# A change to a kernel

A Trainium2 kernel in raw Bass. Each change is traced through the code before it is run; then its result is given, and at the end why.

## The inputs

From the reference program:

~~~python
D_MODEL = 1024
BATCH = 1
SEQ = 256
DEPTH = 1
DEC_BATCH = 8
DEC_SEQ = 4
PAST_LEN = 2048
PAGE_SIZE = 128
LRU_WIDTH = D_MODEL
LRU_HEADS = 16
LRU_HEAD_DIM = LRU_WIDTH // LRU_HEADS
CONV_WIDTH = 4
LRU_C = 8.0
POOL_WIDTH = D_MODEL
POOL_WINDOWS = (2, 4, 8, 16)
POOL_GROUPS = len(POOL_WINDOWS)
POOL_GROUP_DIM = POOL_WIDTH // POOL_GROUPS
POOL_BUF = max(POOL_WINDOWS) - 1
N_EXPERTS = 32
TOP_K = 4
D_EXPERT = D_MODEL
SWIGLU_LIMIT = 7.0
SWIGLU_ALPHA = 1.702
PLE_DIM = 256
EPS = 1e-6
IN_COLS = LRU_WIDTH + POOL_WIDTH + 2 * D_MODEL
kernel_name = "hybrid_rglru_pool_moe_decode_step"
~~~

The reference program's inputs, by name, type and shape:

~~~text
x_prompt: float32 [1, 256, 1024]
x_sample: float32 [8, 4, 1024]
p_prompt: float32 [1, 1, 256, 256]
p_sample: float32 [1, 8, 4, 256]
state_lru_h: float32 [1, 8, 1024]
state_conv: float32 [1, 8, 3, 1024]
state_pool: float32 [1, 8, 15, 1024]
g_mix: float32 [1, 1024]
w_in: float32 [1, 1024, 4096]
conv_w: float32 [1, 4, 1024]
conv_b: float32 [1, 1024]
w_rg_a: float32 [1, 16, 64, 64]
b_rg_a: float32 [1, 1024]
w_rg_x: float32 [1, 16, 64, 64]
b_rg_x: float32 [1, 1024]
lru_lambda: float32 [1, 1024]
pool_w: float32 [1, 4, 256, 256]
pool_scale: float32 [1, 1024]
w_proj_a: float32 [1, 1024, 1024]
w_proj_b: float32 [1, 1024, 1024]
w_out: float32 [1, 1024, 1024]
g_moe: float32 [1, 1024]
w_router: float32 [1, 1024, 32]
b_router: float32 [1, 32]
w_gate_up: float32 [1, 32, 1024, 2048]
b_gate_up: float32 [1, 32, 2048]
w_down: float32 [1, 32, 1024, 1024]
b_down: float32 [1, 32, 1024]
g_ple: float32 [1, 1024]
w_ple_gate: float32 [1, 1024, 1024]
w_ple: float32 [1, 256, 1024]
g_ple_post: float32 [1, 1024]
g_final: float32 [1024]
~~~

## The kernel

This version passes the check below. Parts that the changes do not touch are left out, as marked.

~~~python
from contextlib import ExitStack
import concourse.bass as bass
from concourse import mybir
ALU = mybir.AluOpType
ACT = mybir.ActivationFunctionType
AX = mybir.AxisListType
F32 = mybir.dt.float32
BF16 = mybir.dt.bfloat16
I32 = mybir.dt.int32
U32 = mybir.dt.uint32
P = 128
D = 1024
KC = D // P
SEQ = 256
DB, DS = 8, 4
NTOK = SEQ + DB * DS
# ... lines 17 to 19 left out
CONV = 4
PB = 15
PG = 4
WIN = [2, 4, 8, 16]
HIST = DB * (PB + 1 + CONV - 1)
SQUARE = 32
HIST_PAD = P + SQUARE
PLE = 256
EPS = 1e-6
NE = 32
TOPK = 4
CAP = 64
PASSES = -(-NTOK // CAP)
NCH = NE * PASSES
LIMIT, ALPHA = 7.0, 1.702
XA_W = (CONV - 1) + SEQ + DB * (CONV - 1 + DS)
XC_W = XA_W - (CONV - 1)
XB_W = PB + SEQ + DB * (PB + DS)
SLOTS = 8
FRONT = [("in", 0, 0), ("in", 2, 1), ("in", 4, 2), ("in", 1, 3), ("in", 3, 4), ("in", 5, 5),
# ... lines 40 to 48 left out
PAIRS = NE // 2
QUADS = NE // 4
LATE_QUAD = 4
LAST = NE - 4
# ... lines 53 to 56 left out
TILES = [2, 0, 1]
# ... lines 58 to 62 left out
GU_PIECES, PIECES = KC // 2, KC // 2 + 2
# ... lines 64 to 66 left out
BIAS_PARTS = 3
BIAS_ROWS = BIAS_PARTS * NE
# ... lines 69 to 75 left out
    at = ring_turn(n) - SLOTS
# ... lines 77 to 79 left out
def front_pieces():
    uses, turn = [0] * SLOTS, {}
    for w, j, s in FRONT:
# ... lines 83 to 97 left out
    ring, at = [0, 1, 2, 7], [0]
# ... lines 99 to 110 left out
    at[0] = 1
# ... lines 112 to 152 left out
def hybrid_layer(nc, x_prompt, x_sample, p_prompt, p_sample, state_lru_h, state_conv, state_pool,
# ... lines 154 to 160 left out
    with ctx:
        def sb(name, shape, dt=F32):
            return ctx.enter_context(nc.sbuf_tensor(name, shape, dt))
        def sem(name):
            return ctx.enter_context(nc.semaphore(name))
# ... lines 166 to 169 left out
        work = sb("work", [P, 5, KC * NTOK])
        uT, ya, yb, ga, gb = (work[:, i, :].rearrange("p (c t) -> p c t", c=KC) for i in range(5))
        ident = sb("ident", [P, P])
        before = sb("before", [P, P], BF16)
# ... lines 174 to 183 left out
        wrouter = sb("wrouter", [P, KC, NE])
        brouter = sb("brouter", [P, NE])
# ... lines 186 to 188 left out
        expert_col = sb("expert_col", [P, NE + 1], BF16)
        hist = carve(KC * HIST_PAD).rearrange("p (c w) -> p c w", c=KC)
        hist_pool, hist_h, hist_conv = (hist[:, :, a:b] for a, b in
                                        ((0, DB * PB), (DB * PB, P), (P, HIST)))
# ... lines 193 to 197 left out
        h_tail = sb("h_tail", [P, KC, DB + 1])
# ... lines 199 to 201 left out
        inv_count = carve(PB)
# ... lines 203 to 205 left out
        logits = sb("logits", [P, TT, NE])
# ... lines 207 to 210 left out
        chosen = sb("chosen", [P, TT, NE])
        member = sb("member", [P, TT, NE], BF16)
        comb = sb("comb", [P, TT, NE])
# ... lines 214 to 216 left out
        passes_f = sb("passes_f", [P, 4])
        passes_i = sb("passes_i", [P, 2], I32)
        flat_u = u_tok[:].rearrange("p t d -> p (t d)")
        flat_x = x_tok[:].rearrange("p t d -> p (t d)")
        xc, r_, i_, a_ = (flat_u[:, k * 2 * XC_W:(k + 1) * 2 * XC_W].rearrange("p (c w) -> p c w", c=2)
# ... lines 222 to 230 stand in the diff
        square_x1 = flat_u[:, 2 * D:3 * D]
        W = KC * NTOK
        xg = flat_w[:, 0:2 * KC * CAP].rearrange("p (i c s) -> p c i s", i=2, c=KC)
        gate = flat_w[:, 1024:1536]
        up = flat_w[:, 1536:2048]
# ... lines 236 to 239 left out
        state_h = flat_w[64:64 + DB + 1, W:W + D]
# ... lines 241 to 269 left out
        landed = [sem(f"ring_landed{s}") for s in range(SLOTS)]
        filled = [sem(f"psum_filled{b}") for b in range(8)]
        emptied = [sem(f"psum_emptied{b}") for b in range(8)]
        x_landed = [sem(f"x_landed{t}") for t in range(TT)]
        extra_landed = [sem(f"extra_landed{x}") for x in range(EXTRAS)]
        h_kept = sem("h_kept")
        comb_ready = sem("comb_ready")
        piece_landed = [sem(f"piece_landed{i}") for i in range(SLOTS)]
# ... lines 278 to 283 stand in the diff
        gates_landed = sem("gates_landed")
        small_landed = sem("small_landed")
        consts_set = sem("consts_set")
        lam_abs = sem("lam_abs")
        lam_exp = sem("lam_exp")
        rstd_ready = sem("rstd_ready")
# ... lines 290 to 341 left out
        lam_set = sem("lam_set")
# ... lines 343 to 346 left out
        def tok(t):
            return slice(t * P, t * P + ROWS[t])
        def prompt_samples(buf, pad):
            return buf[:, pad:pad + SEQ], \
                buf[:, pad + SEQ:pad + SEQ + DB * (pad + DS)].rearrange("p (b w) -> p b w", b=DB)
        def quarter(q):
            rows = ring[:, tail_place(q // 2), :, :].rearrange("p a b -> p (a b)").rearrange("p (k c) -> p k c", k=4)
            return rows[:, 2 * (q % 2):2 * (q % 2) + 2, :]
# ... lines 355 to 370 left out
        def wait_expert_piece(eng, Q, i, q):
# ... lines 372 to 378 left out
            rows = whole_piece(s)
            return [rows[:, D * k:D * k + D] for k in range(4)]
        def own_quarter(q):
            return slice(32 * q, 32 * q + 32)
        def tile_columns(t, h):
            return slice(512 * h, 512 * h + 512) if t < TT - 1 else slice(0, QW)
# ... lines 385 to 430 left out
            def link(self, ins):
                self.need(self(ins))
        FRONT_IN = {"in": w_in[0], "a": w_proj_a[0], "b": w_proj_b[0], "out": w_out[0]}
# ... lines 434 to 436 left out
        def load_vectors(eng, part):
            for at, v in shares[part]:
                rows = v.rearrange("a (c p) -> (a c) p", p=P) if v is not conv_w \
                    else v.rearrange("a k (c p) -> (a k c) p", p=P)
                eng.dma_start(raw_vec[at:at + rows.shape[0], :], rows).then_inc(vec_landed[part], 16)
        block = ctx.enter_context(nc.Block())
        @block.sync
        def _(sp):
            def piece(dst_slot, src):
                return sp.dma_start(ring[:, dst_slot, :, :], src.rearrange("(k p) c -> p k c", p=P))
            def front_piece_used(w, j):
                bank, turn = turns[last_product(w, j)]
                sp.wait_ge(filled[bank], turn + 1)
            for t in range(2):
                sp.dma_start(x_tok[:, t, :], x_prompt[0, P * t:P * t + P, :]).then_inc(x_landed[t], 16)
            sp.dma_start(x_tok[0:32, 2, :], x_sample.rearrange("b t d -> (b t) d")).then_inc(x_landed[2], 16)
            def first_piece(k0, k1, c0):
                rows = FRONT_IN["in"][P * k0:P * k1, c0:c0 + 256].rearrange("(k p) c -> p k c", p=P)
                return sp.dma_start(ring[:, FRONT[0][2], k0:k1, c0:c0 + 256], rows)
            first_piece(0, KC // 2, 0).then_inc(first_landed[0], 16)
            first_piece(KC // 2, KC, 0).then_inc(first_landed[1], 16)
            first_piece(0, KC, 256).then_inc(landed[FRONT[0][2]], 16)
            holder = {FRONT[0][2]: FRONT[0][:2]}
            for w, j, s in FRONT[1:]:
                if (w, j) == ("in", 1):
                    for kind, wg in enumerate((w_rg_a, w_rg_x)):
                        heads = wg[0].rearrange("(c q) i j -> q i c j", q=2)
                        for q in range(2):
# ... lines 465 to 471 stand in the diff
                if s in holder:
                    front_piece_used(*holder[s])
                piece(s, FRONT_IN[w][:, 512 * j:512 * j + 512]).then_inc(landed[s], 16)
                holder[s] = (w, j)
            gu_rows = w_gate_up[0].rearrange("e k c -> (e k) c")
            dn_rows = w_down[0].rearrange("e k c -> (e k) c")
            def piece_used(i, q, quads):
                if q == GU_PIECES - 1 or q == PIECES - 1:
                    chunk_filled(sp, "up" if q < GU_PIECES else "out", quads * 2 + i // 2, i % 2)
                else:
                    sp.wait_ge(piece_used_up[q], quads * 4 + (i + 1))
# ... lines 483 to 486 left out
            def expert_piece(r, q, e):
                if q < GU_PIECES:
                    src = gu_rows[bass.ds(e * D + 2 * P * q, 2 * P), :].rearrange("(p k) c -> p (k c)", k=2)
                else:
                    src = dn_rows[bass.ds(e * D + 4 * P * (q - GU_PIECES), 4 * P), :] \
                        .rearrange("(p k) c -> p (k c)", k=4)
                sp.dma_start(whole_piece(r), src).then_inc(piece_landed[r], 16)
# ... lines 494 to 498 left out
            def piece_rows(n):
# ... lines 500 to 504 left out
                rows = 4 * P * (q - GU_PIECES)
                return w_down[0, e, rows:rows + 4 * P, :].rearrange("(p k) c -> p (k c)", k=4)
            def extra_rows(n, k, dst):
                sp.dma_start(dst, piece_rows(n)[:, D * k:D * k + dst.shape[1]]).then_inc(extra_landed[AHEAD[n]], 16)
            def extra_pieces():
                sp.wait_ge(bias_cast, BIAS_PARTS)
                sp.wait_ge(merged_ready, KC)
# ... lines 512 to 514 left out
                sp.wait_ge(h_kept, 1)
                extra_rows(SLOTS + 1, 0, flat_w[:, W:W + 2 * D])
            def extra_rest():
                sp.wait_ge(squares[1], TT + 1)
                extra_rows(SLOTS, 2, flat_u[:, 2 * D:3 * D])
                sp.wait_ge(comb_ready, 1)
# ... lines 521 to 533 left out
            wait_filled(sp, ("gate", 3, 3))
            wait_filled(sp, ("pool", PG - 1, 1))
            sp.wait_ge(h_scanned, PG)
            sp.wait_ge(mult_ready, PG)
            wait_read(sp, ("z", 15))
# ... lines 539 to 549 left out
            with sp.Fori(OPENING - 1, QUADS - 2) as quads:
                quad_pieces(quads, quads * 4 + 4)
            sp.wait_ge(passes_ready, 1)
            more = sp.value_load(passes_i[0:1, 1:2], min_val=0, max_val=PASSES - 1)
            with sp.If(more > 0):
                with sp.Fori(0, more) as c:
                    with sp.Fori(0, QUADS) as q4:
                        quad_pieces(c * QUADS + q4 + (QUADS - 2), q4 * 4)
            quad_pieces(more * QUADS + (QUADS - 2), LAST)
            for q in range(4):
                ring_place_used(more * QUADS + (QUADS - 1), q // 2)
                sp.dma_start(quarter(q), w_ple_gate[0][256 * q:256 * q + 256, :]
                             .rearrange("(k p) c -> p k c", p=P)).then_inc(t_landed, 16)
            for t in range(2):
                sp.wait_ge(y_ready, t + 1)
                sp.dma_start(y_prompt[0, P * t:P * t + P, :], y_tok[:, t, :]).then_inc(y_stored, 16)
            sp.wait_ge(y_ready, TT)
            for q in range(QUARTERS):
                sp.dma_start(y_sample.rearrange("b t d -> (b t) d")[:, QW * q:QW * q + QW],
                             y_tok[own_quarter(q), 2, 0:QW]).then_inc(y_stored, 16)
            sp.wait_ge(y_stored, 16 * (2 + QUARTERS))
        @block.gpsimd
        def _(pool):
            nc.gpsimd.memset(ident[:], 0.0).then_inc(pool_step, 1)
            nc.gpsimd.memset(before[:], 1.0).then_inc(pool_step, 1)
            pool.wait_ge(pool_step, 2)
            nc.gpsimd.affine_select(out=ident[:], in_=ident[:], compare_op=ALU.not_equal, fill=1.0, base=0,
# ... lines 577 to 581 left out
                           allow_small_or_imprecise_dtypes=True).then_inc(consts_set, 1)
            nc.gpsimd.iota(iota_slot[:], pattern=[[1, CAP]], base=1, channel_multiplier=0,
                           allow_small_or_imprecise_dtypes=True).then_inc(consts_set, 1)
            nc.gpsimd.iota(iota_pass[:], pattern=[[CAP, PASSES]], base=0, channel_multiplier=0,
                           allow_small_or_imprecise_dtypes=True).then_inc(consts_set, 1)
            load_vectors(pool, 2)
# ... lines 588 to 596 stand in the diff
            for t in range(2):
                pool.dma_start(p_tok[t], p_prompt[0, 0, P * t:P * t + P, :]).then_inc(p_landed, 16)
            pool.wait_ge(mixed_ready, PG)
            pool.dma_start(pool_sample[0, :, 0:PB - DS, :], state_pool[0, :, DS:PB, :]).then_inc(state_stored, 16)
            for t in range(2):
                pool.dma_start(x_tok[:, t, :], x_prompt[0, P * t:P * t + P, :]).then_inc(x_back, 16)
# ... lines 603 to 608 left out
            for i in range(BIAS_PARTS):
                pool.dma_start(bias[NE * i:NE * i + NE, 0:2 * D], b_gate_up[0]).then_inc(bias_landed, 16)
                pool.dma_start(bias[NE * i:NE * i + NE, 2 * D:3 * D], b_down[0]).then_inc(bias_landed, 16)
# ... lines 612 to 620 left out
            stores = [
# ... lines 622 to 624 left out
                (h_sample[0], state_h[1:1 + DB, :]),
            ]
            for b in range(DB):
                at = 16 + DS * b
                stores += [(conv_sample[0, b], state_z[at + 1:at + DS, 0, :]),
                           (pool_sample[0, b, PB - DS:PB, :], state_z[at:at + DS, 1, :])]
            for dst, src in stores:
                pool.dma_start(dst, src).then_inc(state_stored, 16)
# ... lines 633 to 645 left out
        def _(pe):
# ... lines 647 to 651 left out
            def turn_block(bank, col, src, rows, width=P):
                return pe.transpose(ps[0:width, bank, col:col + rows], src, ident[0:rows, 0:rows])
# ... lines 654 to 658 left out
            def wait_piece(w, j):
                s, turn = piece_turn[(w, j)]
                pe.wait_ge(landed[s], 16 * (turn + 1))
# ... lines 662 to 680 left out
            def quarter_products(b, ks, rows, weights, merged=False):
                for k in ks:
                    if merged:
                        pe.wait_ge(merged_ready, k + 1)
                    for q in range(QUARTERS):
                        mm = pe.matmul(ps[own_quarter(q), b, 0:QW], rows[k], weights(k, q), start=(k == 0),
                                       stop=(k == len(rows) - 1))
# ... lines 688 to 714 left out
            def spread_factors():
                pe.wait_ge(rstd_ready, 1)
                b = begin("rstd")
                for t in range(TT):
                    mm = pe.matmul(ps[:, b, t * P:t * P + ROWS[t]],
                                   stat[0:ROWS[t], 0, 3, t:t + 1].to_broadcast([ROWS[t], P]),
                                   ident[0:ROWS[t], 0:ROWS[t]], start=True, stop=True)
                mm.then_inc(filled[b], 1)
            seen = set()
            for n, c in enumerate(z_order()):
                s, _ = piece_turn[("in", c // 4)]
                if c // 4 not in seen and n >= RAW_BLOCKS:
                    wait_piece("in", c // 4)
                    seen.add(c // 4)
# ... lines 729 to 736 left out
                if p is not None:
# ... lines 738 to 740 left out
                    for i in range(2):
                        for q in range(2):
                            own = slice(64 * q, 64 * q + 64)
                            product(("gate", p, 2 * i + q), [(gate_a[own, 2 * p + i, :], xc[own, i, :])],
# ... lines 745 to 772 left out
            def router_logits(t):
                M = min(ROWS[t], 64)
                for k in range(KC):
                    if k % 4 == 0 and t < TT - 1 or k == 0:
                        wait_read(pe, ("xT", t, k // 4))
                    for r in range(0, ROWS[t], M):
                        channels = uT[:, k, t * P + r:t * P + r + M] if t != TILES[-1] else xT_last[:, k, r:r + M]
                        mm = pe.matmul(ps[r:r + M, logits_bank, t * NE:t * NE + NE], channels,
                                       wrouter[:, k, :], start=(k == 0), stop=(k == KC - 1))
                mm.then_inc(filled[logits_bank] if t == TILES[-1] else logits_ready, 1)
            def out_block(half, t, ks, b):
                for k in ks:
                    mm = pe.matmul(ps[0:ROWS[t], b, :], out_rows[t][k], out_weights[half][k],
                                   start=(k == 0), stop=(k == KC - 1))
                if KC - 1 in ks:
# ... lines 788 to 860 left out
            def embed():
# ... lines 862 to 873 left out
                for t, h in HALVES:
                    rows = [pT[:, k, tok(t)] for k in range(2)]
# ... lines 876 to 893 left out
            def turn_hidden(m, s):
                pe.wait_ge(hidden_ready, m * 2 + (s + 1))
                b = begin_chunk(pe, "hT", m, s)
                for j, block in enumerate(h_blocks):
                    mm = pe.transpose(ps[:, b, j * P:j * P + P], block, ident[:])
# ... lines 899 to 974 left out
            def turn_pair_weights(m):
                pe.wait_ge(sel_w_ready, m + 1)
                pe.wait_ge(emptied[B_S], m * 2 + bank_uses[B_S])
                for t in range(TT):
                    mm = pe.transpose(ps[:, B_S, t * P:t * P + P], sel_w[:, t, :], ident[:])
                mm.then_inc(filled[B_S], 1)
            def quad(Q, late, embeds=False, last=False):
                for j in range(2):
# ... lines 983 to 1011 left out
                    if not (last and j == 1):
                        for h in range(2):
                            gather(m + 1, h, late or embeds)
            pe.wait_ge(bias_cast, BIAS_PARTS)
# ... lines 1016 to 1028 left out
            quad(more * QUADS + (QUADS - 1), True, last=True)
# ... lines 1030 to 1066 left out
        def _(act):
# ... lines 1068 to 1070 left out
            def square_sums(g, t, src, scratch):
                nc.scalar.activation(scratch[0:ROWS[t], :], src, ACT.Square,
                                     accum_out=stat[0:ROWS[t], g, 0, t:t + 1]).then_inc(squares[g], 1)
            def tile_squares(g, t, src, scratch):
                n = D if t < TT - 1 else QW
                nc.scalar.activation(scratch[:, 0:n], src[:, 0:n], ACT.Square, accum_out=stat[:, g, 0, t:t + 1]) \
# ... lines 1077 to 1087 left out
            nc.scalar.activation(lam[:, 2, :], lam[:, 1, :], ACT.Exp, scale=-1.0).then_inc(lam_exp, 1)
            def z_block(name, buf, pad, hist, tail_buf):
# ... lines 1090 to 1097 left out
                nc.scalar.copy(samples[:, :, pad:], z[:, SEQ:NTOK].rearrange("p (b t) -> p b t", b=DB))
                nc.scalar.copy(samples[:, :, 0:pad], hist.rearrange("p (b t) -> p b t", b=DB))
                nc.scalar.copy(tail_buf, z[:, NTOK - TAIL:NTOK]).then_inc(emptied[b], 1)
            def z_lru(p, i):
                c = 2 * p + i
                z_block(("z", c), xa[:, p % 2, i * XA_W:(i + 1) * XA_W], CONV - 1, hist_conv[:, c, :],
                        tail_a[:, c, :])
# ... lines 1105 to 1111 stand in the diff
                    act.wait_ge(h_scanned, p)
                for kind, dst, bias in ((0, r_, V_BRA), (1, i_, V_BRX)):
                    for i in range(2):
                        c = 2 * p + i
                        for q in range(2):
                            b = wait_filled(act, ("gate", p, 2 * i + q))
                            own = slice(64 * q, 64 * q + 64)
                            src = own if kind == 0 else slice(64 - 64 * q, 128 - 64 * q)
                            ins = nc.scalar.activation(dst[own, i, :], ps[src, b, 0:XC_W], ACT.Sigmoid,
                                                       bias=vec[own, bias + c:bias + c + 1])
# ... lines 1122 to 1127 left out
                if p == 0:
                    act.wait_ge(lam_set, 1)
# ... lines 1130 to 1133 left out
                for i in range(2):
                    last = nc.scalar.activation(r_[:, i, :], r_[:, i, :], ACT.Tanh,
                                                scale=lam[:, 7, 2 * p + i:2 * p + i + 1])
                last.then_inc(decay_ready, 1)
# ... lines 1138 to 1141 left out
            def lru_out(p):
                act.wait_ge(h_scanned, p + 1)
                for i in range(2):
                    nc.scalar.copy(ya[:, 2 * p + i, 0:SEQ], xc[:, i, 0:SEQ])
                    last = nc.scalar.copy(ya[:, 2 * p + i, SEQ:NTOK].rearrange("p (b t) -> p b t", b=DB),
                                          xc[:, i, SEQ:XC_W].rearrange("p (b w) -> p b w", b=DB)[:, :, CONV - 1:])
                last.then_inc(ya_ready, 1)
# ... lines 1149 to 1154 left out
            def z_gate(c):
                b = wait_filled(act, ("z", c))
                dst = ga[:, c - 16, :] if c < 24 else gb[:, c - 24, :]
                nc.scalar.activation(dst, ps[:, b, 0:NTOK], ACT.Sigmoid).then_inc(emptied[b], 1)
            act.wait_ge(conv_turned, 1)
# ... lines 1160 to 1183 left out
            act.wait_ge(bias_landed, 16 * 2 * BIAS_PARTS)
            wait_filled(act, ("b", KC - 1))
            for i in range(BIAS_PARTS):
                rows = BIAS_ROWS - NE * i
                if i:
                    act.wait_ge(bias_rest, i)
                nc.scalar.copy(bias_parts[0:rows, :], bias[0:rows, :]).then_inc(bias_cast, 1)
# ... lines 1191 to 1194 left out
            def keep_channels(t, h):
# ... lines 1196 to 1201 left out
                dst = uT[:, :, tok(t)] if t != TILES[-1] else xT_last
                nc.scalar.copy(dst[:, 4 * h:4 * h + 4, :],
                               ps[:, b, :].rearrange("p (c t) -> p c t", c=4)[:, :, 0:ROWS[t]]) \
                    .then_inc(emptied[b], 1)
            act.wait_ge(bias_cast, BIAS_PARTS)
# ... lines 1207 to 1243 left out
            def embedded(t, h):
                b = wait_filled(act, ("ple", t, h))
                own = tile_columns(t, h)
                nc.scalar.copy(ple[:, t, own], ps[:, b, 0:own.stop - own.start]).then_inc(emptied[b], 1)
# ... lines 1248 to 1251 left out
            def keep_tails():
                for h in range(2):
                    wait_filled(act, ("state", 2, h))
                for i in (2, 0, 1):
                    for h in range(2):
                        b = wait_filled(act, ("state", i, h))
                        dst = state_h[:, 512 * h:512 * h + 512] if i == 2 else \
                            state_z[0:TAIL, i, 512 * h:512 * h + 512]
                        nc.scalar.copy(dst, ps[0:DB + 1 if i == 2 else TAIL, b, :]).then_inc(emptied[b], 1)
# ... lines 1261 to 1265 left out
            def keep_embedding():
# ... lines 1267 to 1273 left out
                act.wait_ge(state_stored, 16 * (5 + 2 * DB))
# ... lines 1275 to 1294 left out
            def keep_output(m, s, share=False):
                b = chunk_filled(act, "out", m, s)
                rows = o_pair[CAP * s:CAP * s + CAP, :]
                if share:
                    nc.scalar.copy(rows[:, 0:512], ps[0:CAP, b, :]).then_inc(o_half, 1)
                    return
                nc.scalar.copy(rows[:, 0:512], ps[0:CAP, b, :])
                nc.scalar.copy(rows[:, 512:1024], ps[CAP:2 * CAP, b, :]).then_inc(emptied[b], 1)
# ... lines 1303 to 1365 left out
        def _(dve):
# ... lines 1367 to 1372 left out
            for k in range(PB):
                V.memset(inv_count[:, k:k + 1], 1.0 / (k + 1))
            step.link(V.memset(xa[:].rearrange("p b (c w) -> p (b c) w", c=2)[:, :, 0:CONV - 1], 0.0))
            def mean(g, rows, cols):
                V.tensor_scalar(stat[0:rows, g, 1, cols], stat[0:rows, g, 0, cols], 1.0 / D, EPS,
                                ALU.mult, ALU.add).then_inc(means[g], 1)
# ... lines 1379 to 1381 left out
            for c in range(KC):
# ... lines 1383 to 1385 left out
                if c == 1:
                    dve.wait_ge(squares[0], TT)
                    mean(0, P, slice(0, TT))
                if c == 3:
                    dve.wait_ge(roots[0], 1)
                    V.reciprocal(stat[:, 0, 3, :], stat[:, 0, 2, :]).then_inc(rstd_ready, 1)
# ... lines 1392 to 1397 left out
            for c in range(KC):
                wait_read(dve, ("uT", c))
                V.tensor_tensor(uT[:, c, :], rawT[:, c, :], rstd_row, ALU.mult).then_inc(u_scaled, 1)
            for n in range(1, RAW_BLOCKS):
                scale_raw_block(n)
            V.memset(xb[:, :, 0:PB], 0.0).then_inc(pads_set, 1)
# ... lines 1404 to 1442 stand in the diff
                if p:
                    dve.wait_ge(ya_ready, p)
                before_ = [0, 0]
                for k in range(CONV):
                    for i in range(2):
                        c = 2 * p + i
                        src = xa[:, p % 2, i * XA_W + k:i * XA_W + k + XC_W]
                        w = vec[:, V_CW + k * KC + c:V_CW + k * KC + c + 1]
                        if k == 0:
                            ins = V.tensor_scalar(xc[:, i, :], src, w, vec[:, V_CB + c:V_CB + c + 1],
                                                  ALU.mult, ALU.add)
                        else:
                            step.need(before_[i])
                            ins = V.scalar_tensor_tensor(out=xc[:, i, :], in0=src, scalar=w, in1=xc[:, i, :],
                                                         op0=ALU.mult, op1=ALU.add)
                        if k == CONV - 1 and i == 1:
# ... lines 1459 to 1461 left out
            def pooling(g):
                for i in range(2):
                    wait_read(dve, ("z", 8 + 2 * g + i))
                src, dst, spare = xb, s1, s2
                for lev in range(g + 1):
                    sh = 1 << lev
                    lo = 2 * sh - 1
                    step.link(V.tensor_tensor(dst[:, :, lo:], src[:, :, lo:], src[:, :, lo - sh:XB_W - sh], ALU.add))
                    src, dst, spare = dst, (spare if lev == 0 else src), None
                w = WIN[g]
                head = src[:, :, PB:PB + w - 1]
# ... lines 1473 to 1477 left out
                V.scalar_tensor_tensor(out=mixed[:, :, 0:SEQ], in0=src[:, :, PB:PB + SEQ], scalar=1.0 / w,
                                       in1=xb[:, :, PB:PB + SEQ], op0=ALU.mult, op1=ALU.subtract)
                for i in range(2):
                    own = [prompt_samples(t[:, i, :], PB)[1][:, :, PB:] for t in (src, xb)]
                    last = V.scalar_tensor_tensor(out=mixed[:, i, SEQ:].rearrange("p (b t) -> p b t", b=DB),
                                                  in0=own[0], scalar=1.0 / w, in1=own[1],
                                                  op0=ALU.mult, op1=ALU.subtract)
                last.then_inc(mixed_ready, 1)
            def lru(p):
# ... lines 1487 to 1490 left out
                V.scalar_tensor_tensor(out=sq, in0=sq, scalar=1.0, in1=flat[1], op0=ALU.add, op1=ALU.mult) \
# ... lines 1492 to 1495 left out
                step(V.memset(a_[:, :, SEQ:].rearrange("p c (b w) -> p c b w", b=DB)[:, :, :, CONV - 2:CONV - 1], 0.0))
                dve.wait_ge(mult_ready, p + 1)
                step(V.memset(xa[:, p % 2, :].rearrange("p (c w) -> p c w", c=2)[:, :, 0:CONV - 1], 0.0))
                step.link(V.memset(r_[:, :, 0:1], 1.0))
                step.link(V.tensor_tensor(flat[2], flat[2], flat[1], ALU.mult))
                step.link(V.tensor_copy(i_[:, :, SEQ:].rearrange("p c (b w) -> p c b w", b=DB)[:, :, :, CONV - 2],
                                        hist_h[:, 2 * p:2 * p + 2, :]))
                for i in range(2):
                    last = V.tensor_tensor_scan(out=xc[:, i, :], data0=a_[:, i, :], data1=i_[:, i, :], initial=0.0,
                                                op0=ALU.mult, op1=ALU.add)
# ... lines 1506 to 1517 stand in the diff
            for q in range(1, QUARTERS):
                last = V.tensor_copy(fold[:, own_quarter(q)], fold[:, 0:32])
            last.then_inc(fold_set, 1)
            V.memset(x_tok[:, TT - 1, :], 0.0).then_inc(x_cleared, 1)
            dve.wait_ge(ya_ready, PG)
# ... lines 1523 to 1527 left out
            for c in range(KC):
# ... lines 1529 to 1532 left out
                V.tensor_tensor(ga[:, c, :], ga[:, c, :], gb[:, c, :], ALU.add).then_inc(merged_ready, 1)
                if c in (1, 3):
                    i = (c + 1) // 2
                    rows = BIAS_ROWS - NE * i
                    dve.wait_ge(bias_cast, i)
                    V.tensor_tensor(bias[0:rows, :], bias[0:rows, :], bias_parts[0:rows, :], ALU.subtract) \
# ... lines 1539 to 1548 left out
            def quarter_mean(g, bank):
                return V.tensor_scalar(stat[:, g, 1, 2:3], ps[:, bank, 0:1], 1.0 / D, EPS, ALU.mult, ALU.add)
            def inverse_root(g, t):
                if t < TT - 1:
                    dve.wait_ge(squares[g], t + 1)
                    mean(g, P, slice(t, t + 1))
# ... lines 1555 to 1558 left out
                return V.reciprocal(stat[:, g, 3, t:t + 1], stat[:, g, 2, t:t + 1])
            def add_out(half, t):
                b = wait_filled(dve, ("out", half, t))
                own = tile_columns(t, half)
                x_half = x1[t][:, own]
                V.tensor_tensor(x_half, x_half, ps[:, b, 0:own.stop - own.start], ALU.add).then_inc(emptied[b], 1)
            def factor_of(t, at):
                dve.wait_ge(roots[1], at + 1)
                step.link(V.reciprocal(stat[:, 1, 3, t:t + 1], stat[:, 1, 2, t:t + 1]))
            def mean_of(t, at):
# ... lines 1569 to 1573 left out
                mean(1, P, slice(t, t + 1))
            def choose(t, at):
# ... lines 1576 to 1581 left out
                ins = V.scalar_tensor_tensor(out=logits[0:R, t, :], in0=ps[0:R, b, t * NE:t * NE + NE],
                                             scalar=stat[0:R, 1, 3, t:t + 1], in1=brouter[0:R, :],
                                             op0=ALU.mult, op1=ALU.add)
# ... lines 1585 to 1592 left out
                step.link(V.tensor_tensor(onehot[:, t, :, :], iota_cap[:, 0:NE].unsqueeze(1).to_broadcast([P, TOPK, NE]),
                                          topf[:, t, 0:TOPK].unsqueeze(2).to_broadcast([P, TOPK, NE]), ALU.is_equal))
                step.link(V.tensor_reduce(chosen[:, t, :], onehot[:, t, :, :].rearrange("p k e -> p e k"), AX.X,
                                          ALU.add))
# ... lines 1597 to 1600 left out
            def select_tile(t, n):
                for i in range(2):
                    last = V.tensor_scalar(sel[t][:, CAP * i:CAP * i + CAP], iota_slot[:], column(slot, t, n + i),
                                           stat[:, 1, 3, t:t + 1], ALU.is_equal, ALU.mult)
                return last
            def slots_of(name, tiles):
                b = wait_filled(dve, name)
                return V.scalar_tensor_tensor(out=slot[:, tiles, 0:NE],
                                              in0=ps[:, b, 0:TT * NE].rearrange("p (t e) -> p t e", t=TT)[:, tiles, :],
                                              scalar=1.0, in1=chosen[:, tiles, :], op0=ALU.add, op1=ALU.mult)
            def pick_expert(dst, e, scaled=False):
                col = expert_col[0:BIAS_ROWS, bass.ds(e, 1)] if not isinstance(e, int) else expert_col[0:BIAS_ROWS, e:e + 1]
                if scaled:
                    return V.tensor_scalar(dst[0:BIAS_ROWS, :], col.to_broadcast([BIAS_ROWS, CAP]), 1.0, None, ALU.mult)
                return V.tensor_copy(dst[0:BIAS_ROWS, :], col.to_broadcast([BIAS_ROWS, CAP]))
# ... lines 1616 to 1627 left out
            step.link(V.tensor_scalar(half_sums[:, 0:1], half_sums[:, 0:1], 1.0 / D, EPS, ALU.mult, ALU.add))
            slots_of("rank_ahead", slice(0, TT, 2)).then_inc(emptied[turns["rank_ahead"][0]], 1)
# ... lines 1630 to 1636 left out
            V.tensor_scalar(stat[:, 1, 1, 1:2], half_sums[:, 1:2], 1.0 / D, half_sums[:, 0:1], ALU.mult, ALU.add) \
# ... lines 1638 to 1641 left out
            step.link(slots_of("rank", slice(1, 2)))
# ... lines 1643 to 1646 left out
            for c0 in (0, 2):
                inputs = wait_filled(dve, ("xg", c0))
                for c in (c0, c0 + 1):
                    ins = V.scalar_tensor_tensor(out=xg[:, c, :, :], in0=gathered_block(inputs, c),
                                                 scalar=gain_pairs[:, c:c + 1], in1=xg[:, c, :, :],
                                                 op0=ALU.mult, op1=ALU.add)
                ins.then_inc(emptied[inputs], 1)
            dve.wait_ge(wts_raw, TT)
            step.link(V.reciprocal(wts[:, :, 5:6], wts[:, :, 4:5]))
            step.link(V.tensor_tensor(wts[:, :, 0:TOPK], wts[:, :, 0:TOPK], wts[:, :, 5:6].to_broadcast([P, TT, TOPK]),
                                      ALU.mult))
            step.link(V.tensor_tensor(weighted, onehot, wts[:, :, 0:TOPK].unsqueeze(3)
                                      .to_broadcast([P, TT, TOPK, NE]), ALU.mult))
            V.tensor_reduce(comb[:], weighted.rearrange("p t k e -> p t e k"), AX.X, ALU.add).then_inc(comb_ready, 1)
            dve.wait_ge(comb_ready, 1)
            step(V.tensor_copy(slot[:, :, NCH:NCH + 4], slot[:, :, LAST:NE]))
            V.tensor_reduce(passes_f[0:1, 0:1], ps[0:1, b, TT * NE:TT * NE + NE], AX.X, ALU.max) \
                .then_inc(emptied[b], 1)
            wait_read(dve, "rank")
            for c in range(PASSES - 1, 0, -1):
                at = LAST + NE * (c - 1)
                first = NE - LAST if c == 1 else 0
                step.link(V.tensor_scalar(slot[:, :, at + first:at + NE], slot[:, :, first:NE], float(-CAP * c), None,
                                          ALU.add))
            step.link(V.tensor_scalar(slot[:, :, LAST:NE], slot[:, :, 0:NE - LAST], float(-CAP), None, ALU.add))
# ... lines 1672 to 1676 left out
            step.link(V.tensor_reduce(passes_f[0:1, 1:2], below[0:1, :], AX.X, ALU.add))
            step.link(V.tensor_reduce(passes_f[0:1, 2:3], below[0:1, 1:PASSES], AX.X, ALU.add))
            V.tensor_copy(passes_i[0:1, 0:2], passes_f[0:1, 1:3]).then_inc(passes_ready, 1)
            def gathered(m, late):
                for h, b in enumerate(B_X):
                    dve.wait_ge(filled[b], inputs_gathered(b, m, late))
                    own = slice(4 * h, 4 * h + 4)
                    gains = gain_pairs[:, own].unsqueeze(2).unsqueeze(3).to_broadcast([P, 4, 2, CAP])
                    V.tensor_tensor(xg[:, own, :, :], ps[:, b, :].rearrange("p (c i s) -> p c i s", c=4, i=2), gains,
                                    ALU.mult).then_inc(emptied[b], 1)
            def add_pair(m, late, final=False):
                for t, h in HALVES[-1:] + HALVES[:-1]:
                    bank = pair_bank(t, h)
                    dve.wait_ge(filled[bank], sums_before(bank, m, late, final) + 1)
                    own = tile_columns(t, h)
                    x_half = x2[t][:, own]
                    V.tensor_tensor(x_half, x_half, ps[:, bank, 0:own.stop - own.start], ALU.add) \
                        .then_inc(emptied[bank], 1)
            def scale_embedding():
# ... lines 1696 to 1698 left out
                step.link(V.reciprocal(stat[:, 2, 3, :], stat[:, 2, 2, :]))
# ... lines 1700 to 1703 left out
            def swiglu(m, s):
# ... lines 1705 to 1712 left out
                V.scalar_tensor_tensor(out=up, in0=up, scalar=1.0, in1=gate, op0=ALU.add, op1=ALU.mult) \
                    .then_inc(hidden_ready, 1)
            def quad(Q, e0, late, embeds=False, ends=False):
                for j in range(2):
# ... lines 1717 to 1723 left out
                    if not final:
                        for t in TILES:
                            last = select_tile(t, n + 2)
                        last.then_inc(sel_ready, 1)
                    for q in range(2):
                        for t in range(TT):
                            last = V.tensor_scalar(sel_w[:, t, CAP * q:CAP * q + CAP], iota_slot[:],
                                                   column(slot, t, n + q), column(comb, t, e + q),
                                                   ALU.is_equal, ALU.mult)
                    last.then_inc(sel_w_ready, 1)
# ... lines 1734 to 1776 left out
            V.reciprocal(stat[:, 3, 3, :], stat[:, 3, 2, :]).then_inc(x2_squared, 1)
            dve.wait_ge(g_last_landed, 16 * (1 + QUARTERS))
            for t in range(TT):
                n, gains = (D, g_last) if t < TT - 1 else (QW, g_last_q)
                for h in range(2 if t < TT - 1 else 1):
                    wait_tail_read(dve, ("pg", t, h))
                    own = tile_columns(t, h)
# ... lines 1784 to 1815 left out
~~~

## The check

Each version is built for the chip and then run in the instruction-level simulator with its race detector on. The run must end, and the outputs must be finite and agree with the reference within bounds. A version can fail by a data race, a semaphore race, a deadlock, NaN or inf, wrong values, a read of memory that it has not written, or a refusal by the build. The simulator fills memory that was never written with NaN and refuses most reads of bytes that still belong to an earlier tile.

## Change 1, to the kernel above

~~~diff
--- before.py
+++ after.py
@@ -222,9 +222,9 @@
                           for k in range(4))
         xb, s1, s2 = (flat_x[:, k * 2 * XB_W:(k + 1) * 2 * XB_W].rearrange("p (c w) -> p c w", c=2)
                       for k in range(3))
-        raw_hist = work[:, 3, 0:D]
-        raw_conv = work[:, 3, D:2 * D]
         raw_vec = work[:, 4, 0:P]
+        raw_hist = work[:, 4, P:P + D]
+        raw_conv = work[:, 4, P + D:P + 2 * D]
         flat_w = work[:].rearrange("p a b -> p (a b)")
         bias = flat_u[:, 0:3 * D]
         pT = tails[:].rearrange("p i c t -> p (i c t)")[:, 0:2 * NTOK].rearrange("p (k t) -> p k t", k=2)
@@ -278,6 +278,7 @@
         piece_used_up = [sem(f"piece_used_up{q}") for q in range(PIECES)]
         vec_landed = [sem(f"vec_landed{i}") for i in range(3)]
         hist_landed = sem("hist_landed")
+        conv_landed = sem("conv_landed")
         pad_cleared = sem("pad_cleared")
         conv_turned = sem("conv_turned")
         hist_turned = sem("hist_turned")
@@ -465,7 +466,7 @@
                             at = 64 * (q ^ kind)
                             sp.dma_start(gate_a[64 * q:64 * q + 64, :, at:at + 64], heads[q]) \
                                 .then_inc(gates_landed, 16)
-                    sp.wait_ge(hist_landed, 16 * 3)
+                    sp.wait_ge(hist_landed, 16 * 2)
                     sp.dma_start(poolw[:], pool_w[0].rearrange("g (k p) c -> p g k c", p=P)).then_inc(small_landed, 16)
                     sp.dma_start(wrouter[:], w_router[0].rearrange("(k p) e -> p k e", p=P)).then_inc(small_landed, 16)
                     sp.dma_start(brouter[:], b_router[0:1, :].partition_broadcast(P)).then_inc(small_landed, 16)
@@ -588,9 +589,11 @@
             nc.gpsimd.memset(raw_conv[0:SQUARE, :], 0.0).then_inc(pad_cleared, 1)
             pool.wait_ge(pad_cleared, 1)
             pool.wait_ge(first_landed[1], 16)
+            pool.dma_start(raw_conv[0:DB * (CONV - 1), :], state_conv[0].rearrange("b t d -> (b t) d")) \
+                .then_inc(conv_landed, 16)
+            pool.wait_ge(landed[FRONT[1][2]], 16)
             for dst, src in ((raw_hist[0:DB * PB, :], state_pool[0].rearrange("b t d -> (b t) d")),
-                             (raw_hist[DB * PB:P, :], state_lru_h[0]),
-                             (raw_conv[0:DB * (CONV - 1), :], state_conv[0].rearrange("b t d -> (b t) d"))):
+                             (raw_hist[DB * PB:P, :], state_lru_h[0])):
                 pool.dma_start(dst, src).then_inc(hist_landed, 16)
             pool.wait_ge(mixed_ready, 1)
             pool.dma_start(wple[:], w_ple[0].rearrange("(k p) c -> p k c", p=P)).then_inc(p_landed, 16)
@@ -1105,7 +1108,7 @@
             def z_pool(p, i):
                 c = 2 * p + i
                 act.wait_ge(mixed_ready, p) if p else act.wait_ge(pads_set, 1)
-                act.wait_ge(hist_turned, 1)
+                act.wait_ge(hist_turned, 2 if p else 1)
                 z_block(("z", 8 + c), xb[:, i, :], PB, hist_pool[:, c, :], tail_b[:, c, :])
             def lru_gates(p, between=None):
                 if p:
@@ -1404,39 +1407,37 @@
             b = wait_filled(dve, "vec1")
             V.tensor_copy(vec[:, V_CW:NVEC], ps[:, b, V_CW:NVEC]).then_inc(emptied[b], 1)
             wait_read(dve, "vec1")
-            for i in range(BIAS_PARTS):
-                rows = slice(NE * i, NE * i + NE)
-                V.tensor_copy(expert_col[rows, 0:NE], ident[rows, rows])
-                V.tensor_copy(expert_col[rows, NE:NE + 1], ident[rows, NE * i:NE * i + 1])
             lm = vec[:, V_LAM:V_LAM + KC]
             L = [lam[:, k, :] for k in range(12)]
             step.link(V.tensor_scalar(L[0], lm, -1.0, None, ALU.mult))
             V.tensor_tensor(L[1], lm, L[0], ALU.max).then_inc(lam_abs, 1)
             step.link(V.tensor_scalar(L[3], L[0], 0.0, None, ALU.max))
-            dve.wait_ge(lam_exp, 1)
-            step.link(V.tensor_scalar(L[4], L[2], 2.0, None, ALU.add))
-            step.link(V.reciprocal(L[5], L[4]))
-            step.link(V.tensor_tensor(L[8], L[2], L[5], ALU.mult))
-            step.link(V.tensor_tensor(L[9], L[8], L[8], ALU.mult))
-            step.link(V.tensor_scalar(L[10], L[9], 1.0 / 17, None, ALU.mult))
-            for m in range(15, 1, -2):
-                step.link(V.scalar_tensor_tensor(out=L[10], in0=L[10], scalar=1.0 / m, in1=L[9], op0=ALU.add,
-                                                 op1=ALU.mult))
-            step.link(V.scalar_tensor_tensor(out=L[11], in0=L[10], scalar=1.0, in1=L[8], op0=ALU.add, op1=ALU.mult))
-            step.link(V.scalar_tensor_tensor(out=L[11], in0=L[11], scalar=2.0, in1=L[3], op0=ALU.mult, op1=ALU.add))
-            V.tensor_scalar(L[6], L[11], -8.0, None, ALU.mult)
-            V.tensor_scalar(L[7], L[11], 8.0, None, ALU.mult).then_inc(lam_set, 1)
-            def turn_squares(dst, src, rows, at):
+            def turn_squares(dst, src, rows, at, ks):
                 for j in range(P // SQUARE):
                     own = slice(SQUARE * j, SQUARE * j + SQUARE)
-                    last = V.transpose(dst[own, :, at:at + SQUARE],
-                                       src[rows, :].rearrange("p (k c) -> p k c", k=KC)[:, :, own])
+                    last = V.transpose(dst[own, ks, at:at + SQUARE],
+                                       src[rows, :].rearrange("p (k c) -> p k c", k=KC)[:, ks, own])
                 return last
-            dve.wait_ge(hist_landed, 16 * 3)
-            turn_squares(hist, raw_conv, slice(0, SQUARE), P).then_inc(conv_turned, 1)
-            for q in range(P // SQUARE):
-                last = turn_squares(hist, raw_hist, slice(SQUARE * q, SQUARE * q + SQUARE), SQUARE * q)
-            last.then_inc(hist_turned, 1)
+            def turn_histories(ks):
+                for q in range(P // SQUARE):
+                    last = turn_squares(hist, raw_hist, slice(SQUARE * q, SQUARE * q + SQUARE), SQUARE * q, ks)
+                last.then_inc(hist_turned, 1)
+            def softplus_rest():
+                dve.wait_ge(lam_exp, 1)
+                step.link(V.tensor_scalar(L[4], L[2], 2.0, None, ALU.add))
+                step.link(V.reciprocal(L[5], L[4]))
+                step.link(V.tensor_tensor(L[8], L[2], L[5], ALU.mult))
+                step.link(V.tensor_tensor(L[9], L[8], L[8], ALU.mult))
+                step.link(V.tensor_scalar(L[10], L[9], 1.0 / 17, None, ALU.mult))
+                for m in range(15, 1, -2):
+                    step.link(V.scalar_tensor_tensor(out=L[10], in0=L[10], scalar=1.0 / m, in1=L[9], op0=ALU.add,
+                                                     op1=ALU.mult))
+                step.link(V.scalar_tensor_tensor(out=L[11], in0=L[10], scalar=1.0, in1=L[8], op0=ALU.add, op1=ALU.mult))
+                step.link(V.scalar_tensor_tensor(out=L[11], in0=L[11], scalar=2.0, in1=L[3], op0=ALU.mult, op1=ALU.add))
+                V.tensor_scalar(L[6], L[11], -8.0, None, ALU.mult)
+                V.tensor_scalar(L[7], L[11], 8.0, None, ALU.mult).then_inc(lam_set, 1)
+            dve.wait_ge(conv_landed, 16)
+            turn_squares(hist, raw_conv, slice(0, SQUARE), P, slice(0, KC)).then_inc(conv_turned, 1)
             def conv(p):
                 for i in range(2):
                     wait_read(dve, ("z", 2 * p + i))
@@ -1506,12 +1507,22 @@
                 last.then_inc(h_scanned, 1)
             for p in range(4):
                 conv(p)
+                if p == 0:
+                    dve.wait_ge(hist_landed, 16 * 2)
+                    turn_histories(slice(0, 2))
+                    softplus_rest()
                 pooling(p)
+                if p == 0:
+                    turn_histories(slice(2, KC))
                 lru(p)
             dve.wait_ge(small_landed, 16 * SMALL_LOADS)
             V.tensor_tensor(wrouter[:], wrouter[:], vec[:, V_GMOE:V_GMOE + KC].unsqueeze(2).to_broadcast([P, KC, NE]),
                             ALU.mult).then_inc(router_scaled, 1)
             dve.wait_ge(mixed_ready, PG)
+            for i in range(BIAS_PARTS):
+                rows = slice(NE * i, NE * i + NE)
+                V.tensor_copy(expert_col[rows, 0:NE], ident[rows, rows])
+                V.tensor_copy(expert_col[rows, NE:NE + 1], ident[rows, NE * i:NE * i + 1])
             step.link(V.tensor_tensor(fold[:, 0:32], ident[:, 0:32], ident[:, 32:64], ALU.add))
             step.link(V.tensor_tensor(fold[:, 0:32], fold[:, 0:32], ident[:, 64:96], ALU.add))
             step.link(V.tensor_tensor(fold[:, 0:32], fold[:, 0:32], ident[:, 96:128], ALU.add))
~~~

### Trace

1. The diff, in order.
   - `raw_hist` and `raw_conv` move from `work[:, 3]` to `work[:, 4]`, columns P to P + 2D.
   - `conv_landed` is a new semaphore.
   - SP's wait on `hist_landed` drops from 48 to 32.
   - Pool loads `raw_conv` first (`conv_landed`), waits on `landed[FRONT[1][2]]`, then loads two history blocks.
   - ACT's `z_pool` waits for `hist_turned` 1 when p = 0 and 2 otherwise.
   - On DVE, `turn_squares` gains a channel slice `ks`, and the history turn splits into channels 0:2 and 2:8. The softplus tail moves behind `conv(0)`, and the `expert_col` copies move behind `mixed_ready` PG.

2. Does the new place fit? NTOK = 256 + 32 = 288, so one row of `work` holds 8 * 288 = 2304 elements. `raw_vec` takes 0 to 128, `raw_hist` 128 to 1152, `raw_conv` 1152 to 2176. 2176 is below 2304 and the three are disjoint. A vector load in flight therefore cannot touch the Pool memset of `raw_conv[0:SQUARE, :]`.

3. Who else writes row 4? Row 4 is `gb`. The printed writer is `z_gate(c)` with c of 24 or more, on ACT. The last read of `raw_hist` is the second DVE turn, which sets `hist_turned` to 2. ACT meets `act.wait_ge(hist_turned, 2 if p else 1)` in `z_pool(1, i)`, for block z10. z10 comes from input piece 2, second in FRONT. Block 24 comes from piece 6, which is not among the first six. If ACT takes z10 before z24, as that order suggests, the write is behind the reads. ACT's full call order is left out. Row 3, `ga`, receives blocks 16 to 23 and no longer holds the raw rows, so those writes need no ordering with the turns. Where `mixed`, `rawT` and the square scratch live is also left out.

4. Is every raw byte written before it is read? The memset covers rows 0 to 31 of `raw_conv`. Pool waits for `pad_cleared`, and the DMA then writes rows 0 to 23. DVE waits for `conv_landed` 16, a full count from one DMA. DVE turns rows 0 to 31, so rows 24 to 31 are zeros. The memset is seen through Pool's wait and the DMA. `raw_hist` gets rows 0 to 119 and 120 to 127, two DMAs giving 32. Both waits on `hist_landed` ask for 32, the sum of both. The Trainium skill's DMA page warns that a partial count shared by two DMAs proves nothing; here only the total is awaited, so that case does not arise.

5. Can Pool's new wait hang or be met by the wrong increment? FRONT[1] is ("in", 2, 1), slot 1. SP issues FRONT[1] and FRONT[2] before it reaches ("in", 1) and its wait for `hist_landed` 32. The first 16 on `landed[1]` thus needs nothing from Pool. A second load of slot 1 comes later in SP's stream, behind the `hist_landed` wait, so behind Pool's wait too. Only the first load can satisfy 16. There is no cycle and no ambiguity.

6. Do the turn slices cover what is read? First turn: q = 0 to 3, j = 0 to 3, `dst[own, 0:2, 32q:32q+32]` from `[rows 32q.., 0:2, own]`, which gives channels 0 and 1 in all 128 columns. `z_pool(0, i)` reads channels 0 and 1. Second turn: channels 2 to 7; `z_pool(1, i)` reads 2 and 3, and `z_pool(3, 1)` reads 7, all after count 2. The conv turn uses `slice(0, KC)` at column 128, all channels, with `conv_turned` as before. The second turn writes channels 2 to 7, disjoint from 0 and 1. Each transpose remains 32-row, 32-column blocks within SBUF, 4-byte elements.

7. Does the new DVE order deadlock with ACT? DVE: `conv(0)` needs z0 and z1. ACT's z0 and z1 need `conv_turned`, set earlier. Then come `hist_landed`, the first turn and the softplus tail, then `pooling(0)`, which needs z8 and z9. ACT's z8 and z9 need `pads_set` and `hist_turned` 1, already given. A cycle would need ACT to take z8 before z1, but piece 0 is first in FRONT and the raw blocks precede the rest. `softplus_rest` needs `lam_exp`, issued by ACT before the z blocks once `lam_abs` arrives; `lam_abs` still comes before the conv turn. ACT's wait for `lam_set` in `lru_gates(0)` is answered before `pooling(0)`, so even if ACT takes gates before z8 it is served. `z_pool(1)` needs `mixed_ready` 1 and then count 2, with no ACT work between. The middle and last trips add nothing.

8. Is the softplus data still sound? `L[3]` is written under `step.link`, hence waited. `L[2]` comes from ACT and is awaited. The remaining links are unchanged. `conv(0)` reads `vec`, not `lam`, so the delay leaves it no missing input. The printed ACT reader of `lam[:, 7]` is behind `lam_set`.

9. Is `hist_h` readable in `lru`? It copies channels 2p and 2p + 1 on DVE. The skill's Vector page says the DRAIN does not protect a same-engine read after a write. For lru(0), channels 0 and 1 were turned before the softplus links and pooling links, each a completion wait on a later DVE instruction. In addition `step.link(V.memset(r_[:, :, 0:1], 1.0))` and the link after it stand just before the copy, behind the second turn. The hazard closes on those waits. For p of 1 or more the channels come from the second turn, and the `step.link` waits of `lru(0)` stand between that turn and the copy.

10. `expert_col`: both copies read `ident`, as the `fold` lines beside them do, and write their own tensor. The linked `fold` adds come next, so completion is awaited before later DVE readers such as `pick_expert`. The printed uses are all in the expert phase, after this point. Partition starts 0, 32, 64 equal those of the source. Nothing printed reads the tensor earlier.

11. Weighing: no printed line gives a certain fault. The riskiest new access is the late read of `raw_hist` inside `gb`; it is closed by ACT's `hist_turned` 2 wait in `z_pool(1)` ahead of block 24, provided the unprinted call order follows the pieces. The residual risk is an unprinted early tenant of row 4, which would show as a race. The forecast is a pass.

Verdict before the run: it passes the check (chance of passing: 80 in 100).

### Result

The version passed the check. It also gave the right result on a Trainium2 chip.

## Why change 1 passed

A near version failed with a data race:

~~~text
RaceCondition: Single-core race (core 0)
READ(work) without proper synchronization with prior op WRITE(work) which is Activation instruction #33, but this READ is only synchronized with Activation instructions through #32.
Prior Instruction I-5108 : ACT Activation wait:S[psum_filled2]>=3 out=[dt.float32@work_set+6912:[[11520, 128], [1, 288]]] in=[dt.float32@ps_set+1024:[[4096, 128], [1, 288]], 0, 1, 0] func=ActivationFunctionType.Sigmoid  update:S[psum_emptied2]++1
Current Instruction I-6064 : DVE StreamTranspose out=[dt.float32@ring_set+28064:[[32768, 32], [160, 6], [1, 32]]] in=[dt.float32@work_set+7168:[[11520, 32], [128, 6], [1, 32]]] 
~~~

From that version to this one:

~~~diff
--- before.py
+++ after.py
@@ -223,7 +223,7 @@
         xb, s1, s2 = (flat_x[:, k * 2 * XB_W:(k + 1) * 2 * XB_W].rearrange("p (c w) -> p c w", c=2)
                       for k in range(3))
-        raw_hist = work[:, 3, 0:D]
-        raw_conv = work[:, 3, D:2 * D]
         raw_vec = work[:, 4, 0:P]
+        raw_hist = work[:, 4, P:P + D]
+        raw_conv = work[:, 4, P + D:P + 2 * D]
         flat_w = work[:].rearrange("p a b -> p (a b)")
         bias = flat_u[:, 0:3 * D]
~~~

The easiest break is the late second turn. `turn_histories(slice(2, KC))` now reads `raw_hist` after `pooling(0)`, when ACT is already writing gate blocks into `work`.

The near version kept `raw_hist = work[:, 3, 0:D]`, which is `ga`. In its message the write starts at 6912 = 3 * 2304, 288 wide, so it is `z_gate(16)` into `ga[:, 0, :]`. The read starts at 7168, with six steps of 128: channel blocks 2 to 7 of `raw_hist`. Elements 7168 to 7199 are in both. Block 16 comes from piece 4, third in `FRONT`. The transpose was synchronized with Activation only through #32, while the write is #33.

In this version `raw_hist = work[:, 4, P:P + D]` lies in `gb`, whose printed writer is `z_gate` for blocks 24 and up, from piece 6, outside the first six loads. ACT must first pass `act.wait_ge(hist_turned, 2 if p else 1)` in `z_pool(1, i)`, and `last.then_inc(hist_turned, 1)` on the second turn supplies the 2. That ACT reaches this wait before block 24 is likely from `FRONT`; the call order is not printed. The rule, from the message, is that an access must be synchronized with the earlier conflicting one on another engine.

The trace in hindsight. Step 3 decided it: it found `gb` as the new tenant and the `hist_turned` 2 wait as the guard, and noted that blocks 16 to 23 go to row 3. It did not say that the write of block 16 would have raced at the old place, which the near version's message shows. Its "If ACT takes z10 before z24" was a guess, since ACT's call order is left out; the simulator's pass settles that no race was reported on `work`, and the separate chip run gave the right result. Step 3 also left open where `mixed`, `rawT` and the square scratch live; the same pass settles that they bring no reported race. Step 7 leaned on unprinted ACT order too, and the run ended without a hang.

To carry over. When a change delays the last read of a staging area that shares bytes with later outputs, find the first writer of those bytes on each other engine and check that it passes a wait on the delayed read. Moving the area to bytes written later helps only if a wait or barrier that covers the delayed read comes before that writer.
